# A change to a kernel

A Trainium2 kernel in raw Bass. Each change is traced through the code before it is run; then its result is given, and at the end why.

## The inputs

From the reference program:

~~~python
D_MODEL = 1024
BATCH = 1
SEQ = 256
DEPTH = 2
GRID_W = 64
CTX_LEN = 256
N_MOD = 6
HEAD_DIM = 64
N_DIR = 2
RMS_EPS = 1e-6
DN_HEADS = (3 * D_MODEL) // (8 * HEAD_DIM)
DN_HEAD_DIM = HEAD_DIM
DN_WIDTH = DN_HEADS * DN_HEAD_DIM
DN_CONV = 3
DN_CHUNK = 64
SW_Q_HEADS = (3 * D_MODEL) // (8 * HEAD_DIM)
SW_KV_HEADS = SW_Q_HEADS // 3
SW_HEAD_DIM = HEAD_DIM
SW_WIDTH = SW_Q_HEADS * SW_HEAD_DIM
SW_KV_WIDTH = SW_KV_HEADS * SW_HEAD_DIM
SW_WINDOW = 128
SW_BLOCK = 128
ROPE_THETA = 10000.0
NEG_INF = -1e30
HY_CH = D_MODEL - DN_WIDTH - SW_WIDTH
HY_ORDER = 2
HY_CONV = 3
HY_BANDS = 16
HY_EMB = 1 + 2 * HY_BANDS
HY_FFN = 64
HY_FAST_DECAY = 0.3
HY_SLOW_DECAY = 1.5
HY_TARGET = 1e-2
IN_SIZES = (3 * DN_WIDTH, DN_WIDTH, N_DIR * DN_HEADS, N_DIR * DN_HEADS, (HY_ORDER + 1) * HY_CH, SW_WIDTH, SW_KV_WIDTH, SW_KV_WIDTH)
N_IN = sum(IN_SIZES)
DENSE_FF = 256 * ((8 * D_MODEL // 3 + 255) // 256)
N_EXPERTS = 8
TOP_K = 2
EXPERT_FF = 7 * D_MODEL // 2
N_MOE = DEPTH // 2
~~~

The reference program's inputs, by name, type and shape:

~~~text
x: float32 [1, 256, 1024]
c: float32 [1, 1024]
ctx: float32 [1, 256, 1024]
c_ctx: float32 [1024]
w_mod: float32 [2, 1024, 6144]
b_mod: float32 [2, 6144]
norm_mix_g: float32 [2, 1024]
norm_ffn_g: float32 [2, 1024]
w_in: float32 [2, 1024, 2968]
dn_conv_w: float32 [2, 3, 1152]
dn_a_log: float32 [2, 2, 6]
dn_dt_bias: float32 [2, 2, 6]
dn_norm_g: float32 [2, 64]
hy_conv_w: float32 [2, 3, 768]
hy_w1: float32 [2, 33, 64]
hy_b1: float32 [2, 64]
hy_freq1: float32 [2, 64]
hy_w2: float32 [2, 64, 64]
hy_b2: float32 [2, 64]
hy_freq2: float32 [2, 64]
hy_w3: float32 [2, 64, 1024]
hy_b3: float32 [2, 1024]
hy_skip: float32 [2, 2, 256]
sw_sink: float32 [2, 6]
w_out: float32 [2, 1024, 1024]
ffn_w_gate: float32 [1, 1024, 2816]
ffn_w_up: float32 [1, 1024, 2816]
ffn_w_down: float32 [1, 2816, 1024]
moe_router: float32 [1, 1024, 8]
moe_w_gate: float32 [1, 8, 1024, 3584]
moe_w_up: float32 [1, 8, 1024, 3584]
moe_w_down: float32 [1, 8, 3584, 1024]
final_norm_g: float32 [1024]
~~~

## The kernel

This version passes the check below. Parts that the changes do not touch are left out, as marked.

~~~python
from contextlib import ExitStack
import numpy as np
import concourse.bass as bass
from concourse import mybir
P = 128
ALU = mybir.AluOpType
ACT = mybir.ActivationFunctionType
F32 = mybir.dt.float32
U32 = mybir.dt.uint32
X_AXIS = mybir.AxisListType.X
D_MODEL = 1024
SEQ = 256
N_TOK = 2 * SEQ
N_LAYERS = 2
HEAD = 64
DN_HEADS = 6
# ... lines 17 to 29 left out
TT = N_TOK // P
N_MOD_TILES = 6 * KT
PAIRS = DN_HEADS // 2
DIRS = 2
PROBS = DIRS * DN_HEADS
DN_TILES = 3 * PAIRS
HY_TILES = 3 * HY_CH // P
SW_TILES = SW_HEADS // 2
CHUNK = P
LEVELS = 7
# ... lines 40 to 52 left out
NARROW = 64
MOE_F = 4 * P
MOE_ROUNDS = FFN_EXPERT // MOE_F
(K_ID, K_ONE, K_BLK, K_INC, K_LVL, K_COS, K_SIN, K_ROT, K_BAND, K_IOTA, K_END) = np.cumsum(
    [0, P, P, P, 2 * P, 2 * LEVELS * P, SEQ, SEQ, P, 2 * N_TOK, P]).tolist()
# ... lines 58 to 69 left out
    for lv in range(LEVELS):
# ... lines 71 to 105 left out
    both = np.stack([win, win], axis=1)
    both[0, 1] = 0.0
    h[:, H_WIN:H_WIN + 4 * HY_CH] = both.reshape(2, P, 2 * HY_CH).transpose(1, 0, 2).reshape(P, -1)
    return k, h
def build(nc, a, out):
    with ExitStack() as ctx:
        def sb(name, shape, dt=F32):
            return ctx.enter_context(nc.sbuf_tensor(name, shape, dt))
        def sem(name):
            return ctx.enter_context(nc.semaphore(name))
        ps = [ctx.enter_context(nc.psum_tensor(f"bank{i}", [P, 512], F32)) for i in range(8)]
        ring = sb("ring", [P, RING, SLOT])
        con = sb("con", [P, K_END])
        xT = sb("xT", [P, KT, N_TOK])
        hT = sb("hT", [P, KT, N_TOK])
# ... lines 121 to 128 left out
        qkv = sb("qkv", [P, DN_TILES, N_TOK])
# ... lines 130 to 173 left out
        ktok, at = carve(0, TT, DN_HEADS * HEAD)
        vtok, at = carve(at, TT, DN_HEADS * HEAD)
        gt, at = carve(at, TT, PROBS)
        bt, at = carve(at, TT, PROBS)
        gc, at = carve(at, TT, PROBS)
        eg, at = carve(at, TT, PROBS)
        gtmp, at = carve(at, TT, PROBS)
        gtmp2, at = carve(at, TT, PROBS)
        kds, at = carve(at, PROBS)
        Amat, at = carve(at, PROBS, CHUNK)
        Xm, at = carve(at, PROBS, CHUNK)
        XT, at = carve(at, PROBS, CHUNK)
        Bm, at = carve(at, PROBS, CHUNK)
        QK, at = carve(at, PROBS, CHUNK)
        egb, at = carve(at, 2 * PAIRS, CHUNK)
        kb, at = carve(at, 2 * PAIRS, CHUNK)
        state, at = carve(at, 2 * PAIRS, P)
        kd, at = carve(at, 2 * PAIRS, P)
        rhs, at = carve(at, PROBS, HEAD)
        Am, at = carve(at, PROBS, CHUNK)
        qd, at = carve(at, 2 * PAIRS, CHUNK)
        vnew = kb.rearrange("p a b -> p (a b)").rearrange("p (q d) -> p q d", q=PROBS)
# ... lines 196 to 226 left out
        ident = con[:, K_ID:K_ID + P]
# ... lines 228 to 258 left out
        phase = sem("phase")
        dve_chain, act_chain, pool_chain = sem("dve_chain"), sem("act_chain"), sem("pool_chain")
        slot_full = [sem(f"slot_full{i}") for i in range(RING)]
        setup_in, rows_in, router_in = sem("setup_in"), sem("rows_in"), sem("router_in")
        mod_copied = sem("mod_copied")
        mod_ready = sem("mod_ready")
        normed = sem("normed")
        proj_ready = sem("proj_ready")
        conv_done = sem("conv_done")
        copy_done = sem("copy_done")
        score_ready, score_read = sem("score_ready"), sem("score_read")
        max_ready, exp_ready, prob_ready = sem("max_ready"), sem("exp_ready"), sem("prob_ready")
        turn_ready, turn_read = sem("turn_ready"), sem("turn_read")
# ... lines 272 to 277 stand in the diff
        slot_used = sem("slot_used")
        xg_ready, matok_turned = sem("xg_ready"), sem("matok_turned")
        aT_ready, y_copied = sem("aT_ready"), sem("y_copied")
        gathered, scattered = sem("gathered"), sem("scattered")
        meta_ready, gpass_set = sem("meta_ready"), sem("gpass_set")
        rows_out, out_done = sem("rows_out"), sem("out_done")
        w_in_v = a["w_in"].rearrange("l (k p) n -> l p k n", p=P)
        w_out_v = a["w_out"]
        w_mod_v = a["w_mod"].rearrange("l (k p) n -> l p k n", p=P)
# ... lines 287 to 319 left out
        def out_slot_loads(layer, j, s):
            cols = slice(j * 2 * P, (j + 1) * 2 * P)
# ... lines 322 to 341 left out
        for layer in range(N_LAYERS):
# ... lines 343 to 362 left out
        for n, (loads, _) in enumerate(plan):
# ... lines 364 to 374 left out
        def _(sp):
# ... lines 376 to 378 left out
            for s, (loads, _) in enumerate(plan):
                if s == 0:
                    sp.dma_start(con[:, :], a["k_con"]).then_inc(setup_in, 16)
# ... lines 382 to 434 left out
            def end_phase(self):
                self.phases += 1
                self.eng.drain().then_inc(phase, 1)
                self.eng.wait_ge(phase, 4 * self.phases)
        STEP_TILES = [(0, 1), (1, 0), (2, 3), (3, 2)]
        GROUPS = [(g, g // 2, slice(3 * g, 3 * g + 3)) for g in range(4)]
        def col(q):
            return q // DN_HEADS * DN_HEADS + q % PAIRS * 2 + q // PAIRS % 2
        def cols3(g):
            return slice(col(3 * g), col(3 * g) + 2 * PAIRS - 1, 2)
        ended = []
        def three(b):
            return ps[b][:, 0:3 * P].rearrange("p (a b) -> p a b", a=3)
        def six(b):
            return ps[b][:, 0:DN_HEADS * HEAD].rearrange("p (a b) -> p a b", a=DN_HEADS)
        def seg(ap, lo):
            return ap[:, lo:N_TOK].rearrange("p (s t) -> p s t", t=SEQ)
        def mask(col, n=3):
            return con[:, col:col + P].unsqueeze(1).to_broadcast([P, n, P])
        def over(ap, n):
            return ap.unsqueeze(2).to_broadcast([P, ap.shape[1], n])
# ... lines 456 to 467 left out
        def lvl_index(layer, i, lv, g):
            return ((layer * 4 + i) * (LEVELS - 1) + lv - 1) * 4 + g
        @block.tensor
        def _(pe):
# ... lines 472 to 554 left out
            def attention(layer):
# ... lines 556 to 562 left out
                def scores(n):
                    lat, i, half, qt = todo[n]
                    rows_ = slice(half * HEAD, (half + 1) * HEAD)
# ... lines 566 to 579 left out
                def values(n):
                    lat, i, half, qt = todo[n]
                    rows_ = slice(half * HEAD, (half + 1) * HEAD)
# ... lines 583 to 598 left out
            def delta(layer, lo):
# ... lines 600 to 605 left out
                for t in range(TT):
                    for kind in range(2):
                        for i in range(PAIRS):
                            T.transpose(ps[2 * t + kind][:, i * P:(i + 1) * P],
                                        qkv[:, (kind + 1) * PAIRS + i, t * P:(t + 1) * P], ident)
                link.end_phase()
                link.end_phase()
                for t in range(TT):
                    for d in range(DIRS):
                        c = t * PROBS + d * DN_HEADS
                        T.matmul(ps[0][:, c:c + DN_HEADS], con[:, K_INC + d * P:K_INC + (d + 1) * P],
                                 gt[:, t, d * DN_HEADS:(d + 1) * DN_HEADS], start=True, stop=True)
                link.end_phase()
# ... lines 619 to 665 stand in the diff
                            last.then_inc(b_ready, 1)
                        for g, d, qs in GROUPS:
                            ix = lvl_index(layer, i, lv, g)
# ... lines 669 to 674 stand in the diff
                                             start=True, stop=True)
# ... lines 676 to 696 stand in the diff
                                         qd[:, d * PAIRS + j, :], start=True, stop=False, skip_group_check=True)
                                for half in range(2):
                                    q = d * DN_HEADS + half * PAIRS + j
# ... lines 700 to 709 stand in the diff
                link.end_phase()
                link.end_phase()
                link.end_phase()
            def gate_up(R, ft, sg, lo, first):
                if not first:
                    pe.wait_ge(act_ready, 2 * R + ft - 1)
                for which in range(2):
                    for k in range(KT):
                        last = T.matmul(ps[2 * ft + which][:, lo:N_TOK], wide(sg + which)[:, k, ft * P:(ft + 1) * P],
                                        hT[:, k, lo:N_TOK], start=(k == 0), stop=(k == KT - 1))
# ... lines 720 to 729 left out
            for layer in range(N_LAYERS):
# ... lines 731 to 805 left out
                else:
# ... lines 807 to 844 left out
                    def expert(pi, narrow):
# ... lines 846 to 848 left out
                        def project(bank, j):
                            for h in range(2):
                                full_moe(j + h)
                                for k in range(4):
                                    for ct in range(2 if narrow else 1):
                                        r_ = slice(ct * NARROW, (ct + 1) * NARROW) if narrow else slice(0, P)
                                        c_ = slice(ct * 2 * P, (ct + 1) * 2 * P) if narrow else slice(0, MOE_F)
# ... lines 856 to 867 left out
                        def down(r, j):
# ... lines 869 to 871 left out
                            for h in range(2):
                                full_moe(j + h)
                                for f in range(2):
                                    for half in range(2):
                                        r_ = slice(half * NARROW, (half + 1) * NARROW) if narrow else slice(0, P)
# ... lines 877 to 904 left out
                        for d in range(KT):
                            r_ = slice(d // 4 * NARROW, (d // 4 + 1) * NARROW) if narrow else slice(0, P)
# ... lines 907 to 932 left out
        def _(ac):
# ... lines 934 to 943 left out
            def modulated(which, lo, base):
                for k in range(KT):
                    ac.wait_ge(normed, base + k + 1)
                    for st_ in range(lo // SEQ, 2):
                        cols = slice(st_ * SEQ, (st_ + 1) * SEQ)
# ... lines 949 to 984 left out
            def attention(layer):
# ... lines 986 to 988 left out
                def exps(n):
# ... lines 990 to 993 left out
                    ac.wait_ge(max_ready, base + n + 1)
# ... lines 995 to 997 left out
                    ac.wait_ge(exp_ready, base + n + 1)
                def copies(n):
                    nk = 4 if todo[n][0] else 2
                    ac.wait_ge(turn_ready, base + n + 1)
                    if n >= 2:
                        ac.wait_ge(pv_ready, base + n - 1)
                    A.copy(pT[:, n % 2, 0:nk * P], ps[2 + n % 2][:, 0:nk * P]).then_inc(turn_read, 1)
                    ac.wait_ge(turn_read, base + n + 1)
# ... lines 1006 to 1011 left out
            def delta(layer, lo):
# ... lines 1013 to 1019 left out
                link(A.activation(gtmp[:, :, :], gtmp[:, :, :], ACT.Exp, scale=-1.0))
                link(A.activation(gtmp2[:, :, :], gtmp[:, :, :], ACT.Ln, bias=one_col))
                link(A.activation(rows[:, 0:12], rows[:, 0:12], ACT.Exp))
                link.end_phase()
                link.end_phase()
                link.end_phase()
                for t in range(TT):
                    link(A.copy(ktok[:, t, :], ps[2 * t][:, 0:3 * P]))
                link.end_phase()
                link.end_phase()
                link(A.copy(gc[:, :, :].rearrange("p a b -> p (a b)"), ps[0][:, 0:TT * PROBS]))
# ... lines 1031 to 1050 stand in the diff
                            ac.wait_ge(b_ready, ix + 1)
                            if lv > 1:
# ... lines 1053 to 1067 stand in the diff
                link.end_phase()
                for j in range(PAIRS):
                    link(A.activation(XT_flat(j)[:, lo:N_TOK], ps[j][:, lo:N_TOK], ACT.Sqrt, scale=1.0 / HEAD,
                                      bias=eps_col))
                link.end_phase()
                link.end_phase()
            def silus(R, ft, lo, first):
                ac.wait_ge(gu_ready, 2 * R + ft + 1)
                if not first:
                    ac.wait_ge(act_ready, 2 * R + ft - 1)
                A.activation(sil[:, ft, lo:N_TOK], ps[2 * ft][:, lo:N_TOK], ACT.Silu).then_inc(sil_ready, 1)
            n_normed = 0
            for layer in range(N_LAYERS):
                last_layer = layer == N_LAYERS - 1
                lo = SEQ if last_layer else 0
                for b in range(MOD_SLOTS // 2):
                    ac.wait_ge(mod_ready, layer * MOD_SLOTS + 2 * b + 2)
                    A.copy(modr(b), ps[2 + b % 6][0:2, :]).then_inc(mod_copied, 1)
# ... lines 1086 to 1091 left out
                for n in range(2, len(kinds)):
# ... lines 1093 to 1095 left out
                    if kind == "dn":
                        who, per, upto = read_before(n)
                        ac.wait_ge(who, layer * per + upto)
                        link(A.activation(qkv[:, i, :], qkv[:, i, :], ACT.Silu))
                        continue
                    ac.wait_ge(proj_ready, layer * len(kinds) + n + 1)
                    _, per, upto = read_before(n)
                    if kind == "z":
                        A.activation(zz[:, i, lo:N_TOK], ps[n % 4][:, lo:N_TOK], ACT.Silu).then_inc(copy_done, 1)
                    elif kind == "q":
                        A.copy(qT[:, i, lo:N_TOK], ps[n % 4][:, lo:N_TOK]).then_inc(copy_done, 1)
                    else:
                        A.copy(kT[:, :], ps[n % 4][:, :]).then_inc(copy_done, 1)
                    ac.wait_ge(copy_done, layer * per + upto)
# ... lines 1110 to 1122 left out
                else:
# ... lines 1124 to 1142 left out
                    ac.wait_ge(y_copied, PRIME)
                    link.end_phase()
                    def fetch(pi):
                        A.copy(xg[:, 0:4, :], ps[6][:, :].rearrange("p (a b) -> p a b", a=4))
                        A.copy(xg[:, 4:8, :], ps[7][:, :].rearrange("p (a b) -> p a b", a=4)).then_inc(xg_ready, 1)
                    def copy_turn(pi, r, narrow):
                        ac.wait_ge(matok_turned, pi * MOE_ROUNDS + (PRIME + r + 1))
                        if r >= 2:
                            ac.wait_ge(slot_used, pi * len(MOE_ORDER) + (d_done[r - 2]))
                        elif r == 0:
                            ac.wait_ge(y_copied, pi * 2 + PRIME)
# ... lines 1154 to 1159 left out
                    def expert(pi, narrow):
                        w = MOE_F // 2 if narrow else MOE_F
                        for r in range(MOE_ROUNDS):
                            ac.wait_ge(slot_used, pi * len(MOE_ORDER) + g_done[r])
                            ac.wait_ge(act_ready, pi * MOE_ROUNDS + (A0 + r))
# ... lines 1165 to 1169 left out
                        ac.wait_ge(scattered, pi * KT + PRIME)
                        A.copy(selnow[:, :], selT[:, bass.ds(pi, 1), :].rearrange("p a b -> p (a b)"))
                        ac.wait_ge(slot_used, (pi + 1) * len(MOE_ORDER))
                        for half in range(2):
                            r_ = slice(half * NARROW, (half + 1) * NARROW) if narrow else slice(0, P)
                            A.copy(ytok[r_, half * 512:(half + 1) * 512], ps[4 + half][r_, :]).then_inc(y_copied, 1)
                    def fetch_next(pi):
                        ac.wait_ge(gathered, pi + 2)
                        fetch(pi + 1)
                    ac.wait_ge(gathered, 1)
# ... lines 1180 to 1186 left out
                    ac.wait_ge(meta_ready, 1)
# ... lines 1188 to 1207 left out
        def _(ve):
            link = Link(ve, dve_chain)
            V = nc.vector
            def tt(out, a_, b_, op):
                link(V.tensor_tensor(out, a_, b_, op))
# ... lines 1213 to 1300 left out
            def attention(layer):
# ... lines 1302 to 1309 left out
                def maxima(n):
# ... lines 1311 to 1314 left out
                    ve.wait_ge(score_ready, base + n + 1)
                    if n >= 2:
                        ve.wait_ge(turn_ready, base + n - 1)
                    if lat:
                        band = con[:, K_BAND + qt * N_TOK:K_BAND + (qt + 1) * N_TOK]
                        V.scalar_tensor_tensor(out=sc[:, b, :], in0=ps[b][:, :], scalar=HEAD ** -0.5, in1=band,
                                               op0=ALU.mult, op1=ALU.add).then_inc(score_read, 1)
# ... lines 1322 to 1324 left out
                    ve.wait_ge(score_read, base + n + 1)
# ... lines 1326 to 1328 left out
                def divide(n):
                    b = n % 2
                    keys = N_TOK if todo[n][0] else SEQ
                    ve.wait_ge(exp_ready, base + n + 1)
# ... lines 1333 to 1336 left out
                def outputs(n):
                    lat, i, half, qt = todo[n]
                    rows_ = slice(half * HEAD, (half + 1) * HEAD)
                    ve.wait_ge(pv_ready, base + n + 1)
                    q0 = lat * SEQ + qt * P
                    V.tensor_copy(hT[rows_, PAIRS + 2 + i, q0:q0 + P], ps[4 + n % 2][rows_, 0:P]).then_inc(pv_read, 1)
# ... lines 1343 to 1350 left out
            def delta(layer, lo):
# ... lines 1352 to 1367 left out
                link(V.scalar_tensor_tensor(out=gt[:, :, :], in0=gt[:, :, :], scalar=-1.0,
                                            in1=rows[:, 0:12].unsqueeze(1).to_broadcast([P, TT, PROBS]),
                                            op0=ALU.mult, op1=ALU.mult))
                for i in range(6):
                    link(V.reciprocal(XT_flat(i), XT_flat(i)))
                    link(V.scalar_tensor_tensor(out=qkv[:, i, :], in0=qkv[:, i, :], scalar=(HEAD ** -0.5 if i < 3 else 1.0),
                                                in1=XT_flat(i), op0=ALU.mult, op1=ALU.mult))
                link.end_phase()
                link.end_phase()
                for t in range(TT):
                    link(V.tensor_copy(vtok[:, t, :], ps[2 * t + 1][:, 0:3 * P]))
                link.end_phase()
# ... lines 1380 to 1416 stand in the diff
                            ve.wait_ge(p_ready, ix + 1)
                            if lv < LEVELS - 1:
                                V.tensor_tensor(Xm[:, qs, :], Xm[:, qs, :], three(4 + g % 2 * 2), ALU.subtract)
# ... lines 1420 to 1453 stand in the diff
                for j in range(PAIRS):
                    x_ = XT_flat(j)[:, lo:N_TOK]
                    link(V.reciprocal(x_, x_))
                    link(V.scalar_tensor_tensor(out=x_, in0=x_, scalar=vcol[:, V_DNG:V_DNG + 1], in1=zz[:, j, lo:N_TOK],
                                                op0=ALU.mult, op1=ALU.mult))
                    tt(hT[:, j, lo:N_TOK], hT[:, j, lo:N_TOK], x_, ALU.mult)
                link.end_phase()
            def gated(R, ft, par, lo, first):
                ve.wait_ge(sil_ready, 2 * R + ft + 1)
                if not first:
                    ve.wait_ge(down_ready, KT * (R - 1))
                V.tensor_tensor(act[:, par, ft, lo:N_TOK], sil[:, ft, lo:N_TOK], ps[2 * ft + 1][:, lo:N_TOK],
                                ALU.mult).then_inc(act_ready, 1)
            def add_down(R, lo):
                for d in range(KT):
                    ve.wait_ge(down_ready, KT * R + d + 1)
# ... lines 1470 to 1476 left out
            for layer in range(N_LAYERS):
# ... lines 1478 to 1491 left out
                for n in range(len(kinds)):
                    if kinds[n] in ("z", "q", "k"):
                        continue
                    ve.wait_ge(proj_ready, layer * len(kinds) + n + 1)
                    _, per, upto = read_before(n)
# ... lines 1497 to 1506 left out
                    ve.wait_ge(conv_done, layer * per + upto)
# ... lines 1508 to 1511 left out
                for n in range(KT):
                    ve.wait_ge(mix_ready, layer * KT + n + 1)
# ... lines 1514 to 1530 left out
                else:
# ... lines 1532 to 1577 left out
                    ve.wait_ge(meta_ready, 1)
# ... lines 1579 to 1590 left out
                    def expert(pi, narrow):
                        w = MOE_F // 2 if narrow else MOE_F
                        V.tensor_copy(gpass[:, :], gplace[:, bass.ds(pi, 1)]).then_inc(gpass_set, 1)
                        ve.wait_ge(gpass_set, pi + 1)
                        for r in range(MOE_ROUNDS):
                            ve.wait_ge(sil_ready, pi * MOE_ROUNDS + (SIL0 + r + 1))
                            ve.wait_ge(slot_used, pi * len(MOE_ORDER) + u_done[r])
                            ve.wait_ge(matok_turned, pi * MOE_ROUNDS + (PRIME + r))
                            V.scalar_tensor_tensor(out=matok[:, 0:w], in0=msil[:, 0:w], scalar=gpass, in1=ps[2][:, 0:w],
                                                   op0=ALU.mult, op1=ALU.mult).then_inc(act_ready, 1)
                        for d in range(KT):
                            ve.wait_ge(scattered, pi * KT + (PRIME + d // 2 * 2 + 2))
                            V.scalar_tensor_tensor(out=xT[:, d, SEQ:N_TOK], in0=ps[d // 2][:, d % 2 * SEQ:(d % 2 + 1) * SEQ],
                                                   scalar=mod[:, 5 * KT + d, 1:2], in1=xT[:, d, SEQ:N_TOK],
                                                   op0=ALU.mult, op1=ALU.add).then_inc(down_added, 1)
# ... lines 1606 to 1611 left out
                    ve.wait_ge(meta_ready, 1)
# ... lines 1613 to 1624 left out
            ve.drain().then_inc(rows_out, 1)
            ended.append(link.phases)
        @block.gpsimd
        def _(po):
            link = Link(po, pool_chain)
            G = nc.gpsimd
# ... lines 1631 to 1633 left out
            for layer in range(N_LAYERS):
                last_layer = layer == N_LAYERS - 1
                link(G.memset(hh2[HEAD:HEAD + 1, :], 1.0))
                for dst, src in row_loads(layer):
                    po.dma_start(dst, src).then_inc(rows_in, 16)
                n_before = 2 + 4 + 1
                for _ in range(n_before + HY_PHASES + 3):
                    link.end_phase()
                link(G.memset(state[:, :, :], 0.0))
# ... lines 1643 to 1672 stand in the diff
                if last_layer:
                    po.dma_start(wr[:, :, :], a["moe_router"][0].rearrange("(k p) e -> p k e", p=P)).then_inc(router_in, 16)
                for _ in range(4):
                    link.end_phase()
                for _ in range(9 if last_layer else 1):
                    link.end_phase()
            for _ in range(5):
                link.end_phase()
            ended.append(link.phases)
# ... lines 1682 to 1701 left out
~~~

## The check

Each version is built for the chip and then run in the instruction-level simulator with its race detector on. The run must end, and the outputs must be finite and agree with the reference within bounds. A version can fail by a data race, a semaphore race, a deadlock, NaN or inf, wrong values, a read of memory that it has not written, or a refusal by the build. The simulator fills memory that was never written with NaN and refuses most reads of bytes that still belong to an earlier tile.

## Change 1, to the kernel above

~~~diff
--- before.py
+++ after.py
@@ -272,6 +272,16 @@
         pv_ready, pv_read = sem("pv_ready"), sem("pv_read")
         am_ready, b_ready, b_copied = sem("am_ready"), sem("b_ready"), sem("b_copied")
         p_ready, x_done = sem("p_ready"), sem("x_done")
+        r_ready, diff_ready = sem("r_ready"), sem("diff_ready")
+        egb_ready, decay_ready = sem("egb_ready"), sem("decay_ready")
+        kds_ready, kd_ready = sem("kds_ready"), sem("kd_ready")
+        beta_ready, kb_ready = sem("beta_ready"), sem("kb_ready")
+        kq_ready, qk_read, qk_ready = sem("kq_ready"), sem("qk_read"), sem("qk_ready")
+        kk_ready, a_ready = sem("kk_ready"), sem("a_ready")
+        x0_ready, xt_turned, xm_ready = sem("x0_ready"), sem("xt_turned"), sem("xm_ready")
+        qd_ready, ks_ready, rhs_ready = sem("qd_ready"), sem("ks_ready"), sem("rhs_ready")
+        v_ready, vnew_ready = sem("v_ready"), sem("vnew_ready")
+        out_ready, state_ready = sem("out_ready"), sem("state_ready")
         mix_ready, mix_added = sem("mix_ready"), sem("mix_added")
         gu_ready, sil_ready, act_ready = sem("gu_ready"), sem("sil_ready"), sem("act_ready")
         down_ready, down_added = sem("down_ready"), sem("down_added")
@@ -619,47 +629,72 @@
                 link.end_phase()
                 for i in range(4):
                     want_o = not (layer == N_LAYERS - 1 and i < 2)
+                    G0, D0 = (layer * 4 + i) * 4, (layer * 4 + i) * DIRS
+                    def rows_of(g, n):
+                        h = col(3 * g + n) % DN_HEADS
+                        tile = STEP_TILES[i][g // 2]
+                        return slice(h % 2 * HEAD, (h % 2 + 1) * HEAD), h // 2, slice(tile * P, (tile + 1) * P)
                     for g, d, qs in GROUPS:
                         for n, q in enumerate(range(3 * g, 3 * g + 3)):
                             tile = STEP_TILES[i][d]
-                            T.matmul(ps[g][:, n * P:(n + 1) * P], gt[:, tile, col(q):col(q) + 1].to_broadcast([P, P]),
-                                     con[:, K_INC + d * P:K_INC + (d + 1) * P], start=True, stop=True)
+                            last = T.matmul(ps[g][:, n * P:(n + 1) * P], gt[:, tile, col(q):col(q) + 1].to_broadcast([P, P]),
+                                            con[:, K_INC + d * P:K_INC + (d + 1) * P], start=True, stop=True)
+                        last.then_inc(r_ready, 1)
+                    if i:
+                        pe.wait_ge(state_ready, D0)
                     for d in range(DIRS):
                         tile = STEP_TILES[i][d]
                         for j in range(PAIRS):
                             for half in range(2):
                                 q = d * DN_HEADS + 2 * j + half
                                 r_ = slice(half * HEAD, (half + 1) * HEAD)
-                                T.matmul(ps[4 + d][r_, j * P:(j + 1) * P], gt[:, tile, q:q + 1].to_broadcast([P, HEAD]),
-                                         con[:, K_INC + d * P:K_INC + (d + 1) * P], start=True, stop=True)
-                                T.matmul(ps[6 + d][r_, j * P:(j + 1) * P], bt[:, tile, q:q + 1].to_broadcast([P, HEAD]),
-                                         ident, start=True, stop=True)
-                    link.end_phase()
-                    link.end_phase()
+                                last = T.matmul(ps[4 + d][r_, j * P:(j + 1) * P], bt[:, tile, q:q + 1].to_broadcast([P, HEAD]),
+                                                ident, start=True, stop=True)
+                        last.then_inc(beta_ready, 1)
+                    def kq(g):
+                        for n in range(3):
+                            r_, j, c_ = rows_of(g, n)
+                            last = T.matmul(ps[6 + g % 2][:, n * P:(n + 1) * P], qkv[r_, PAIRS + j, c_], qkv[r_, j, c_],
+                                            start=True, stop=True)
+                        last.then_inc(kq_ready, 1)
+                    def kk(g):
+                        for n in range(3):
+                            r_, j, c_ = rows_of(g, n)
+                            last = T.matmul(ps[4 + g % 2][:, n * P:(n + 1) * P], qkv[r_, PAIRS + j, c_],
+                                            kb[r_, g // 2 * PAIRS + j, :], start=True, stop=True)
+                        last.then_inc(kk_ready, 1)
+                    kq(0)
+                    kq(1)
+                    pe.wait_ge(kb_ready, D0 + 2)
+                    kk(0)
+                    kk(1)
+                    for g in (2, 3):
+                        pe.wait_ge(qk_read, G0 + g - 1)
+                        kq(g)
+                    for g in (2, 3):
+                        pe.wait_ge(a_ready, G0 + g - 1)
+                        kk(g)
+                    for d in range(DIRS):
+                        pe.wait_ge(qk_read, G0 + d + 3)
+                        cols = slice(STEP_TILES[i][d] * P, (STEP_TILES[i][d] + 1) * P)
+                        for j in range(PAIRS):
+                            last = T.matmul(ps[6 + d][:, j * P:(j + 1) * P], qkv[:, PAIRS + j, cols],
+                                            state[:, d * PAIRS + j, :], start=True, stop=True)
+                        last.then_inc(ks_ready, 1)
                     for g, d, qs in GROUPS:
+                        pe.wait_ge(x0_ready, G0 + g + 1)
+                        pe.wait_ge(egb_ready, G0 + g + 1)
                         for n, q in enumerate(range(3 * g, 3 * g + 3)):
-                            h = col(q) % DN_HEADS
-                            rows_ = slice(h % 2 * HEAD, (h % 2 + 1) * HEAD)
-                            cols = slice(STEP_TILES[i][d] * P, (STEP_TILES[i][d] + 1) * P)
-                            k_ = qkv[rows_, PAIRS + h // 2, cols]
-                            T.matmul(ps[g][:, n * P:(n + 1) * P], k_, kb[rows_, d * PAIRS + h // 2, :],
-                                     start=True, stop=True)
-                            T.matmul(ps[4 + g][:, n * P:(n + 1) * P], k_, qkv[rows_, h // 2, cols],
-                                     start=True, stop=True)
-                    link.end_phase()
-                    link.end_phase()
-                    link.end_phase()
-                    for g, d, qs in GROUPS:
-                        for n, q in enumerate(range(3 * g, 3 * g + 3)):
-                            T.transpose(ps[g][:, n * P:(n + 1) * P], XT[:, q, :], ident)
-                    link.end_phase()
-                    link.end_phase()
+                            last = T.transpose(ps[g][:, n * P:(n + 1) * P], XT[:, q, :], ident)
+                        last.then_inc(xt_turned, 1)
                     for lv in range(1, LEVELS):
                         for g, d, qs in GROUPS:
                             ix = lvl_index(layer, i, lv, g)
                             pe.wait_ge(am_ready, ix + 1)
                             if lv > 1:
                                 pe.wait_ge(x_done, ix - 3)
+                            else:
+                                pe.wait_ge(xm_ready, G0 + g + 1)
                             for n, q in enumerate(range(3 * g, 3 * g + 3)):
                                 last = T.matmul(ps[g][:, n * P:(n + 1) * P], Am[:, q, :], Xm[:, q, :],
                                                 start=True, stop=True)
@@ -669,6 +704,8 @@
                             pe.wait_ge(b_copied, ix + 1)
                             if g >= 2:
                                 pe.wait_ge(x_done, ix - 1)
+                            elif lv == 1:
+                                pe.wait_ge(rhs_ready, D0 + 2)
                             for n, q in enumerate(range(3 * g, 3 * g + 3)):
                                 if lv < LEVELS - 1:
                                     T.matmul(ps[4 + g % 2 * 2][:, n * P:(n + 1) * P], XT[:, q, :], Bm[:, q, :],
@@ -676,21 +713,19 @@
                                 last = T.matmul(ps[5 + g % 2 * 2][:, n * P:(n + 1) * P], Bm[:, q, :], XT[:, q, :],
                                                 start=True, stop=True)
                             last.then_inc(p_ready, 1)
-                    link.end_phase()
                     for d in range(DIRS):
-                        cols = slice(STEP_TILES[i][d] * P, (STEP_TILES[i][d] + 1) * P)
-                        for j in range(PAIRS):
-                            T.matmul(ps[d][:, j * P:(j + 1) * P], qkv[:, PAIRS + j, cols], state[:, d * PAIRS + j, :],
-                                     start=True, stop=True)
-                    link.end_phase()
-                    link.end_phase()
-                    for q in range(PROBS):
-                        h = col(q) % DN_HEADS
-                        T.matmul(ps[2 + q // DN_HEADS][:, h * HEAD:(h + 1) * HEAD], XT[:, q, :], rhs[:, col(q), :],
-                                 start=True, stop=True)
-                    link.end_phase()
-                    link.end_phase()
+                        pe.wait_ge(x_done, lvl_index(layer, i, LEVELS - 1, 2 * d + 1) + 1)
+                        for q in range(d * DN_HEADS, (d + 1) * DN_HEADS):
+                            h = col(q) % DN_HEADS
+                            last = T.matmul(ps[2 + d][:, h * HEAD:(h + 1) * HEAD], XT[:, q, :], rhs[:, col(q), :],
+                                            start=True, stop=True)
+                        last.then_inc(v_ready, 1)
                     for d in range(DIRS):
+                        pe.wait_ge(vnew_ready, D0 + d + 1)
+                        pe.wait_ge(kd_ready, D0 + d + 1)
+                        if want_o:
+                            pe.wait_ge(qd_ready, D0 + d + 1)
+                            pe.wait_ge(qk_ready, G0 + 2 * d + 2)
                         for j in range(PAIRS):
                             if want_o:
                                 T.matmul(ps[4 + d][:, j * P:(j + 1) * P], state[:, d * PAIRS + j, :],
@@ -700,10 +735,10 @@
                                     T.matmul(ps[4 + d][half * HEAD:(half + 1) * HEAD, j * P:(j + 1) * P],
                                              vnew[:, col(q), :], QK[:, q, :], start=False, stop=True, skip_group_check=True)
                             q = d * DN_HEADS + 2 * j
-                            T.matmul(ps[6 + d][:, j * P:(j + 1) * P], kd[:, d * PAIRS + j, :],
-                                     vnew[:, q:q + 2, :].rearrange("p a b -> p (a b)"), start=True, stop=True)
-                    link.end_phase()
-                    link.end_phase()
+                            last = T.matmul(ps[6 + d][:, j * P:(j + 1) * P], kd[:, d * PAIRS + j, :],
+                                            vnew[:, q:q + 2, :].rearrange("p a b -> p (a b)"), start=True, stop=True)
+                        last.then_inc(out_ready, 1)
+                link.end_phase()
                 link.end_phase()
                 for j in range(PAIRS):
                     T.matmul(ps[j][:, lo:N_TOK], blk, XT_flat(j)[:, lo:N_TOK], start=True, stop=True)
@@ -1031,20 +1066,20 @@
                 link(A.activation(eg[:, :, :], gc[:, :, :], ACT.Exp))
                 link.end_phase()
                 for i in range(4):
-                    link.end_phase()
-                    for d in range(DIRS):
-                        link(A.activation(egb[:, d * PAIRS:(d + 1) * PAIRS, :], three(4 + d), ACT.Exp))
-                    link.end_phase()
-                    link(A.activation(kds[:, :], kds[:, :], ACT.Exp))
+                    G0, D0 = (layer * 4 + i) * 4, (layer * 4 + i) * DIRS
+                    if i:
+                        ac.wait_ge(state_ready, D0)
                     for g, d, qs in GROUPS:
-                        link(A.activation(Amat[:, qs, :], Amat[:, qs, :], ACT.Exp))
-                    link.end_phase()
-                    link.end_phase()
-                    link.end_phase()
-                    link.end_phase()
-                    for g in range(2):
-                        link(A.copy(Xm[:, 3 * g:3 * g + 3, :], three(g)))
-                    link.end_phase()
+                        r_ = slice(g % 2 * HEAD, (g % 2 + 1) * HEAD)
+                        ac.wait_ge(r_ready, G0 + g + 1)
+                        A.activation(egb[r_, d * PAIRS:(d + 1) * PAIRS, :], three(g)[r_, :, :],
+                                     ACT.Exp).then_inc(egb_ready, 1)
+                        ac.wait_ge(diff_ready, G0 + g + 1)
+                        A.activation(Amat[:, qs, :], Amat[:, qs, :], ACT.Exp).then_inc(decay_ready, 1)
+                    A.activation(kds[:, :], kds[:, :], ACT.Exp).then_inc(kds_ready, 1)
+                    for g, d, qs in GROUPS:
+                        ac.wait_ge(xt_turned, G0 + g + 1)
+                        A.copy(Xm[:, qs, :], three(g)).then_inc(xm_ready, 1)
                     for lv in range(1, LEVELS):
                         for g, d, qs in GROUPS:
                             ix = lvl_index(layer, i, lv, g)
@@ -1053,15 +1088,10 @@
                                 ac.wait_ge(p_ready, ix - 3)
                             A.copy(Bm[:, qs, :], three(g)).then_inc(b_copied, 1)
                             ac.wait_ge(b_copied, ix + 1)
-                    link.end_phase()
-                    link.end_phase()
-                    link.end_phase()
-                    link.end_phase()
                     for d in range(DIRS):
-                        link(A.copy(vnew[:, d * DN_HEADS:(d + 1) * DN_HEADS, :], six(2 + d)))
-                    link.end_phase()
-                    link.end_phase()
-                    link.end_phase()
+                        ac.wait_ge(v_ready, D0 + d + 1)
+                        A.copy(vnew[:, d * DN_HEADS:(d + 1) * DN_HEADS, :], six(2 + d)).then_inc(vnew_ready, 1)
+                link.end_phase()
                 for j in range(PAIRS):
                     link(A.activation(XT_flat(j)[:, lo:N_TOK], hT[:, j, lo:N_TOK], ACT.Square))
                 link.end_phase()
@@ -1380,37 +1410,55 @@
                 link.end_phase()
                 link.end_phase()
                 for i in range(4):
-                    link.end_phase()
+                    G0, D0 = (layer * 4 + i) * 4, (layer * 4 + i) * DIRS
                     for g, d, qs in GROUPS:
                         tile = STEP_TILES[i][d]
+                        end = P - 1 if d == 0 else 0
+                        ve.wait_ge(r_ready, G0 + g + 1)
                         for n, q in enumerate(range(3 * g, 3 * g + 3)):
-                            link(V.tensor_scalar(Amat[:, q, :], ps[g][:, n * P:(n + 1) * P], gc[:, tile, col(q):col(q) + 1], 0.0,
-                                                 ALU.subtract, ALU.min))
-                        end = P - 1 if d == 0 else 0
-                        tt(kds[:, cols3(g)], three(g)[:, :, end:end + 1].rearrange("p a b -> p (a b)"),
-                           gc[:, tile, cols3(g)],
-                           ALU.subtract)
+                            V.tensor_scalar(Amat[:, q, :], ps[g][:, n * P:(n + 1) * P], gc[:, tile, col(q):col(q) + 1], 0.0,
+                                            ALU.subtract, ALU.min)
+                        V.tensor_tensor(kds[:, cols3(g)], three(g)[:, :, end:end + 1].rearrange("p a b -> p (a b)"),
+                                        gc[:, tile, cols3(g)], ALU.subtract).then_inc(diff_ready, 1)
                     for d in range(DIRS):
                         cols = slice(STEP_TILES[i][d] * P, (STEP_TILES[i][d] + 1) * P)
-                        tt(kb[:, d * PAIRS:(d + 1) * PAIRS, :], three(6 + d), qkv[:, PAIRS:2 * PAIRS, cols], ALU.mult)
-                    link.end_phase()
+                        ve.wait_ge(beta_ready, D0 + d + 1)
+                        V.tensor_tensor(kb[:, d * PAIRS:(d + 1) * PAIRS, :], three(4 + d), qkv[:, PAIRS:2 * PAIRS, cols],
+                                        ALU.mult).then_inc(kb_ready, 1)
+                    def mask_scores(g):
+                        ve.wait_ge(kq_ready, G0 + g + 1)
+                        ve.wait_ge(decay_ready, G0 + g + 1)
+                        V.tensor_tensor(QK[:, 3 * g:3 * g + 3, :], three(6 + g % 2), Amat[:, 3 * g:3 * g + 3, :],
+                                        ALU.mult).then_inc(qk_read, 1)
+                    def first_inverse(g):
+                        qs = slice(3 * g, 3 * g + 3)
+                        ve.wait_ge(kk_ready, G0 + g + 1)
+                        V.tensor_tensor(Amat[:, qs, :], three(4 + g % 2), Amat[:, qs, :], ALU.mult).then_inc(a_ready, 1)
+                        ve.wait_ge(a_ready, G0 + g + 1)
+                        tt(XT[:, qs, :], Amat[:, qs, :], mask(K_LVL + g // 2 * LEVELS * P), ALU.mult)
+                        V.tensor_tensor(XT[:, qs, :], mask(K_ID), XT[:, qs, :], ALU.subtract).then_inc(x0_ready, 1)
+                    mask_scores(0)
+                    mask_scores(1)
+                    first_inverse(0)
+                    first_inverse(1)
+                    mask_scores(2)
+                    mask_scores(3)
+                    first_inverse(2)
+                    first_inverse(3)
+                    for d in range(DIRS):
+                        tile = STEP_TILES[i][d]
+                        qs = slice(d * DN_HEADS, (d + 1) * DN_HEADS)
+                        ve.wait_ge(ks_ready, D0 + d + 1)
+                        tt(rhs[:, qs, :], six(6 + d), over(eg[:, tile, qs], HEAD), ALU.mult)
+                        tt(rhs[:, qs, :], vtok[:, tile, :].rearrange("p (a b) -> p a b", a=DN_HEADS), rhs[:, qs, :],
+                           ALU.subtract)
+                        V.tensor_tensor(rhs[:, qs, :], rhs[:, qs, :], over(bt[:, tile, qs], HEAD),
+                                        ALU.mult).then_inc(rhs_ready, 1)
+                    ve.wait_ge(egb_ready, G0 + 4)
                     for d in range(DIRS):
                         cols = slice(STEP_TILES[i][d] * P, (STEP_TILES[i][d] + 1) * P)
-                        tt(qd[:, d * PAIRS:(d + 1) * PAIRS, :], egb[:, d * PAIRS:(d + 1) * PAIRS, :],
-                           qkv[:, 0:PAIRS, cols], ALU.mult)
-                    link.end_phase()
-                    for g, d, qs in GROUPS:
-                        tt(QK[:, qs, :], three(4 + g), Amat[:, qs, :], ALU.mult)
-                        tt(Amat[:, qs, :], three(g), Amat[:, qs, :], ALU.mult)
-                    link.end_phase()
-                    for g, d, qs in GROUPS:
-                        tt(XT[:, qs, :], Amat[:, qs, :], mask(K_LVL + d * LEVELS * P), ALU.mult)
-                        tt(XT[:, qs, :], mask(K_ID), XT[:, qs, :], ALU.subtract)
-                    link.end_phase()
-                    link.end_phase()
-                    for g in range(2, 4):
-                        link(V.tensor_copy(Xm[:, 3 * g:3 * g + 3, :], three(g)))
-                    link.end_phase()
+                        V.tensor_tensor(qd[:, d * PAIRS:(d + 1) * PAIRS, :], egb[:, d * PAIRS:(d + 1) * PAIRS, :],
+                                        qkv[:, 0:PAIRS, cols], ALU.mult).then_inc(qd_ready, 1)
                     for lv in range(1, LEVELS):
                         for g, d, qs in GROUPS:
                             ix = lvl_index(layer, i, lv, g)
@@ -1420,34 +1468,24 @@
                             V.tensor_tensor(XT[:, qs, :], XT[:, qs, :], three(5 + g % 2 * 2),
                                             ALU.subtract).then_inc(x_done, 1)
                             ve.wait_ge(x_done, ix + 1)
-                    link.end_phase()
-                    link.end_phase()
-                    for d in range(DIRS):
-                        tile = STEP_TILES[i][d]
-                        qs = slice(d * DN_HEADS, (d + 1) * DN_HEADS)
-                        tt(rhs[:, qs, :], six(d), over(eg[:, tile, qs], HEAD), ALU.mult)
-                        tt(rhs[:, qs, :], vtok[:, tile, :].rearrange("p (a b) -> p a b", a=DN_HEADS), rhs[:, qs, :],
-                           ALU.subtract)
-                        tt(rhs[:, qs, :], rhs[:, qs, :], over(bt[:, tile, qs], HEAD), ALU.mult)
-                    link.end_phase()
-                    link.end_phase()
-                    link.end_phase()
-                    link.end_phase()
                     for d in range(DIRS):
                         end = P - 1 if d == 0 else 0
                         pd = slice(d * PAIRS, (d + 1) * PAIRS)
+                        ve.wait_ge(out_ready, D0 + d + 1)
+                        tile = STEP_TILES[i][d]
+                        o_ = hT[:, 0:PAIRS, tile * P:(tile + 1) * P]
+                        if i % 2 == 0 and not (layer == N_LAYERS - 1 and i < 2):
+                            V.tensor_copy(o_, three(4 + d))
+                        elif not (layer == N_LAYERS - 1 and i < 2):
+                            V.tensor_tensor(o_, three(4 + d), o_, ALU.add)
                         for half in range(2):
                             r_ = slice(half * HEAD, (half + 1) * HEAD)
                             tt(state[r_, pd, r_], state[r_, pd, r_],
                                egb[r_, pd, end:end + 1].to_broadcast([HEAD, PAIRS, HEAD]), ALU.mult)
-                            tt(state[r_, pd, r_], three(6 + d)[r_, :, r_], state[r_, pd, r_], ALU.add)
-                        tile = STEP_TILES[i][d]
-                        o_ = hT[:, 0:PAIRS, tile * P:(tile + 1) * P]
-                        if i % 2 == 0 and not (layer == N_LAYERS - 1 and i < 2):
-                            link(V.tensor_copy(o_, three(4 + d)))
-                        elif not (layer == N_LAYERS - 1 and i < 2):
-                            tt(o_, three(4 + d), o_, ALU.add)
-                    link.end_phase()
+                            last = V.tensor_tensor(state[r_, pd, r_], three(6 + d)[r_, :, r_], state[r_, pd, r_], ALU.add)
+                        last.then_inc(state_ready, 1)
+                        ve.wait_ge(state_ready, D0 + d + 1)
+                link.end_phase()
                 link.end_phase()
                 link.end_phase()
                 link.end_phase()
@@ -1643,30 +1681,29 @@
                 for _ in range(8):
                     link.end_phase()
                 for i in range(4):
-                    link.end_phase()
-                    link.end_phase()
-                    link.end_phase()
+                    G0, D0 = (layer * 4 + i) * 4, (layer * 4 + i) * DIRS
+                    po.wait_ge(kds_ready, layer * 4 + i + 1)
                     for d in range(DIRS):
                         tile = STEP_TILES[i][d]
                         qs = slice(d * DN_HEADS, (d + 1) * DN_HEADS)
-                        link(G.tensor_tensor(kd[:, d * PAIRS:(d + 1) * PAIRS, :].rearrange("p a (b c) -> p (a b) c", b=2),
-                                             ktok[:, tile, :].rearrange("p (a b) -> p a b", a=DN_HEADS),
-                                             over(kds[:, qs], HEAD), ALU.mult))
-                    link.end_phase()
-                    for g, d, qs in GROUPS:
-                        link(G.tensor_tensor(QK[:, qs, :], QK[:, qs, :], mask(K_INC + d * P), ALU.mult))
-                    link.end_phase()
-                    link.end_phase()
-                    link.end_phase()
+                        G.tensor_tensor(kd[:, d * PAIRS:(d + 1) * PAIRS, :].rearrange("p a (b c) -> p (a b) c", b=2),
+                                        ktok[:, tile, :].rearrange("p (a b) -> p a b", a=DN_HEADS),
+                                        over(kds[:, qs], HEAD), ALU.mult).then_inc(kd_ready, 1)
                     for lv in range(1, LEVELS):
                         for g, d, qs in GROUPS:
                             ix = lvl_index(layer, i, lv, g)
                             if lv > 1:
                                 po.wait_ge(b_ready, ix - 3)
+                            else:
+                                po.wait_ge(a_ready, G0 + g + 1)
                             G.tensor_tensor(Am[:, qs, :], Amat[:, qs, :], mask(K_LVL + (d * LEVELS + lv) * P),
                                             ALU.mult).then_inc(am_ready, 1)
-                    for _ in range(7):
-                        link.end_phase()
+                        if lv == 1:
+                            for g, d, qs in GROUPS:
+                                po.wait_ge(qk_read, G0 + g + 1)
+                                G.tensor_tensor(QK[:, qs, :], QK[:, qs, :], mask(K_INC + d * P),
+                                                ALU.mult).then_inc(qk_ready, 1)
+                link.end_phase()
                 for _ in range(4):
                     link.end_phase()
                 link.end_phase()
~~~

### Trace

1. Hunks in order.
   - Semaphores: 23 new names, `r_ready` to `state_ready`.
   - PE `delta`: bases `G0`, `D0`. R goes to banks 0-3, beta to 4-5, `kq` to 6-7, `kk` to 4-5, `ks` to 6-7, transposes to 0-3. The level loop gains two waits. V goes to 2-3, outputs to 4-5 and state to 6-7. Phase ends become waits.
   - ACT: `egb` now comes from banks 0-3 by row halves; `Amat`, `kds`, all four `Xm` groups and `vnew` follow.
   - DVE: differences, `kb`, `QK`, `Amat`, `XT`, `rhs`, `qd`, levels, outputs, state.
   - Pool: `kd`, `Am`, and the `QK` mask inside level 1.

2. Phase balance. Removed per step on PE: 2+3+2+1+2+2+2 = 14. On ACT: 1+1+4+1+4+3 = 14. On DVE: 1+1+1+1+2+1 before the levels and 2+4+1 after, 14. On Pool: 3+1+3+7 = 14. Each engine gains one `link.end_phase()` after the four steps. The counts agree, so the barrier does not hang.

3. Counters. `G0` is 0, 4, ... 28 and `D0` is 0, 2, ... 14. Each group semaphore rises four times per step, each direction semaphore twice, and `kds_ready` once (wait `layer * 4 + i + 1`). The last waits are `G0 + 4` = 32, `D0 + 2` = 16 and 8. Each new semaphore has one incrementing engine, working in g or d order. `mask_scores` runs 0,1,2,3 and so does `first_inverse`, despite their interleaving. When `want_o` is false, `qd_ready` and `qk_ready` still rise, so later absolute counts hold. No count is met by the wrong increment.

4. Does the new `egb` hold the old values? For g=0, `col(0..2)` = 0, 2, 4: even heads, rows 0-63, pairs 0-2. For g=1 it is 1, 3, 5, rows 64-127. Bank g holds the cumulative gate broadcast over all 128 partitions, so `three(g)[r_, :, :]` gives the old half-row product. Groups 2 and 3 repeat this for d=1. The values and starting partitions are right, and ACT may read PSUM and write SBUF.

5. Can step i+1 overwrite banks 0-3 early? PE issues R with no wait of its own. Banks 0-1 were last read by the level-6 `Bm` copies, covered by `b_copied`. Banks 2-3 were read by the `vnew` copies, covered by `vnew_ready, D0 + d + 1` before the outputs. For i=0 a phase precedes. This closes.

6. Banks 4-7 at the start. Beta writes 4-5 after `state_ready, D0`: at i=1 this is 2, the second increment of step 0, after DVE has read outputs and states. `kq(0)`, `kq(1)` reuse 6-7 behind the same wait. `kk(0)`, `kk(1)` wait `kb_ready, D0 + 2`, the last read of beta. `kq(2)` waits `qk_read, G0 + 1`, and `kk(3)` waits `a_ready, G0 + 2`. `ks` waits `G0 + 3`, then `G0 + 4`, the final reads of banks 6 and 7.

7. Is there a cycle in that interleaving? DVE masks 0 and 1, needing `kq` and decay. ACT needs only R and differences for decay. PE then does `kk(0)`, `kk(1)` from `kb`, and DVE inverts them. PE issues `kq(2)`, `kq(3)` before its `a_ready` wait, so DVE reaches masks 2 and 3; inverses 2 and 3 follow `kk`. PE reaches `ks` after the masks, and DVE reaches `rhs` after the inverses. The transposes need `x0_ready` and `egb_ready`, which depend on no transpose. Pool's `kds_ready` rises before ACT waits for `xt_turned`. No cycle appears.

8. Transposes and levels. Transposes into bank g wait `x0_ready` and `egb_ready`, after DVE and ACT have read R there. ACT copies all `Xm`; level 1 waits `xm_ready`, so overwriting bank g is safe. The level-1 products for g=0 use 4-5 and for g=1 use 6-7. `rhs_ready, D0 + 2` closes the `ks` reads, and it follows all `kk` reads on DVE. A middle trip, level 3 g=2, waits `x_done, ix - 1`, so group 0 has been read from 4-5. After level 6, PE waits for x_done of g=1 and then g=3 before finishing V, so outputs into 4-7 follow all reads.

9. Buffers across steps. `kb` aliases `vnew`: `kk` finishes before `v_ready`, hence before ACT writes `vnew`; DVE writes `kb` only after both `out_ready`. `kd` is rewritten after `kds_ready`, whose ACT stream waits `state_ready`, so after the old output matmuls. `egb` is covered by the same wait. `kds` is read by Pool before `kd_ready`, PE waits for that, and DVE waits for `out_ready`. `Amat` is read by Pool through level 6, ordered by `am_ready`, `b_ready`, `b_copied`, `p_ready`.

10. Is `QK` safe in the last layer for i=0, where PE skips `qk_ready`? Pool masks `QK` at level 1, then produces level-2 `Am`. The Trainium skill says each Q7 core works through Pool instructions in order and completion needs all eight, so level-2 `am_ready` follows the mask's completion. PE waits for it, and DVE's later chain reaches the next `QK` write. Closed.

11. DVE dependencies. The differences have no individual links, but write distinct slices; the final `kds` instruction signals after them on one in-order queue. Every read after write is guarded: `a_ready` for `Amat`, `tt` for the first `XT` and `rhs`, `state_ready` for state. For odd i, `o_` was written before the preceding `state_ready`, which DVE waited on. `first_inverse(0)` overwrites `Amat` that `mask_scores(0)` read, with `mask_scores(1)` between them. The skill's DVE page gives its stale-data warning for reading a fresh write, which is not this case; it does not speak of an overwrite after a read.

12. R is read by two engines. ACT waits `r_ready, G0 + g + 1` and reads `three(g)[r_, :, :]`; DVE waits for the same value and reads all of bank g. Is this a bank conflict? Nothing orders the two reads: ACT waits `diff_ready` only afterwards. The Trainium skill's PSUM page says colliding ACT and DVE reads in one bank and quadrant raise an error on silicon. That is a real hardware hazard. No bytes are changed, so it is not a memory race by values; whether the simulator's race detector counts read against read is not shown.

13. Outputs. `ps[4 + d]` accumulates each pair as before; direction 1 writes banks 5 and 7 while DVE may read 4 and 6 for direction 0. State reads by `ks` and the output matmuls precede `out_ready`, hence DVE's update. The final phase end orders the ACT squares after `hT`.

14. Forecast: no unmet wait, unordered write or wrong operand was found. The riskiest new access is the paired ACT and DVE read of bank g after `r_ready`; its later overwrite is closed by `pe.wait_ge(x0_ready, G0 + g + 1)` with the `egb_ready` wait, but the two reads themselves stay unordered. If the check treats reads as a bank conflict, B comes first. Otherwise the version should pass, which is the likelier result by a modest margin.

Verdict before the run: it passes the check (chance of passing: 64 in 100).

### Result

The version failed with a data race.

~~~text
PsumBankConflict: PSUM bank conflict (core 0): Activation READ(bank0) and the earlier DVE READ(bank0) both use PSUM bank 0, partitions 0-31, and nothing orders them: the earlier instruction is DVE instruction #343 and engine Activation is only synchronized with DVE instructions through #339.
Prior Instruction I-13120 : DVE TensorTensor out=[dt.float32@work_set+3360:[[18500, 128], [2, 3]]] in=[dt.float32@bank0_set+127:[[512, 128], [128, 3]], dt.float32@work_set+3168:[[18500, 128], [2, 3]]] op=AluOpType.subtract  update:S[diff_ready]++1
Current Instruction I-10067 : ACT Activation wait:S[r_ready]>=1 out=[dt.float32@work_set+11052:[[18500, 64], [1, 384]]] in=[dt.float32@bank0_set:[[512, 64], [1, 384]], 0, 1, 0] func=ActivationFunctionType.Exp  update:S[egb_ready]++1
~~~

## Trying a fix

Step 12 found this. DVE #343 is the `kds` subtraction reading bank 0 before `diff_ready`; the Activation waits only `r_ready` >= 1, so knows DVE through #339. All four groups share it. Moving the existing `diff_ready` wait above the `egb` read orders each pair.

~~~diff
--- before.py
+++ after.py
@@ -1073,7 +1073,7 @@
                         r_ = slice(g % 2 * HEAD, (g % 2 + 1) * HEAD)
                         ac.wait_ge(r_ready, G0 + g + 1)
+                        ac.wait_ge(diff_ready, G0 + g + 1)
                         A.activation(egb[r_, d * PAIRS:(d + 1) * PAIRS, :], three(g)[r_, :, :],
                                      ACT.Exp).then_inc(egb_ready, 1)
-                        ac.wait_ge(diff_ready, G0 + g + 1)
                         A.activation(Amat[:, qs, :], Amat[:, qs, :], ACT.Exp).then_inc(decay_ready, 1)
                     A.activation(kds[:, :], kds[:, :], ACT.Exp).then_inc(kds_ready, 1)
~~~

`diff_ready` follows all four DVE reads of bank g, so ACT reads afterwards, and the transposes still wait `egb_ready`. DVE's differences need only PE's `r_ready`, so the earlier wait makes no cycle, and no count changes. The run stopped at step 0's first group, so a later fault in `QK`, the levels or the outputs may have been hidden; recounting their bank reuse found none. Chance of passing: 82 in 100.

The patched version passed the check.

The run confirms that ordering the reads clears the conflict and that no second fault lay behind it in the simulator; the patched version was not run on a chip. The patch cures the fault. It gives up the overlap of ACT's `egb` read with DVE's differences of the same group; differences of later groups may still run beside it. The `r_ready` wait left on ACT is now implied by `diff_ready`.

## Why change 1 failed

The deciding rule, in the PSUM skill page and the message, is that no two engines may use one bank and quadrant unordered, reads included. Before the change ACT exponentiated `three(4 + d)`, while DVE read banks 0-3 and 6-7 in that phase. A chip would be harmed when the reads overlap: the page reports an error and wrong data for readers (this kernel: not run on a chip).

The trace in hindsight. Step 12 found the exact pair and established that nothing orders it, then let it go: "No bytes are changed, so it is not a memory race by values; whether the simulator's race detector counts read against read is not shown." One thing went unchecked. The PSUM page says colliding readers mostly get wrong data, ScalarE read with VectorE read included, so unchanged contents do not make the pair safe.

Step 14 then preferred a pass "by a modest margin" over a fault that step 12 had called "a real hardware hazard". Its list "no unmet wait, unordered write or wrong operand was found" leaves out the unordered reads; its forecast of a pass was false. Steps 1 and 2 recount correctly: 23 new semaphores, and fourteen phase ends removed per step on each engine.

To carry over. When a change moves one engine's operand into a PSUM bank and quadrant that another engine also uses, look for something that orders the two accesses; a wait of both on one producer semaphore does not, and the PSUM page counts read against read as a collision.
